# A change to a kernel

A Trainium2 kernel in raw Bass. Each change is traced through the code before it is run; then its result is given, and at the end why.

## The inputs

From the reference program:

~~~python
D_MODEL = 1024
BATCH = 1
SEQ = 512
DEPTH = 1
CHUNK = 64
NORM_EPS = 1e-6
N_HEADS_A = 4
HEAD_DIM_A = 128
KEY_DIM_A = N_HEADS_A * HEAD_DIM_A
VAL_DIM_A = N_HEADS_A * HEAD_DIM_A
CONV_WIDTH = 4
CONV_DIM = 2 * KEY_DIM_A + VAL_DIM_A
N_Q_HEADS_B = 8
N_KV_HEADS_B = 2
GQA_GROUP = N_Q_HEADS_B // N_KV_HEADS_B
HEAD_DIM_B = 64
Q_DIM_B = N_Q_HEADS_B * HEAD_DIM_B
KV_DIM_B = N_KV_HEADS_B * HEAD_DIM_B
WINDOW = 128
WINDOW_CHUNKS = WINDOW // CHUNK
IN_PROJ_WIDTHS = (CONV_DIM, VAL_DIM_A, N_HEADS_A, N_HEADS_A, Q_DIM_B, KV_DIM_B, KV_DIM_B, D_MODEL, D_MODEL)
IN_PROJ_DIM = sum(IN_PROJ_WIDTHS)
N_EXPERT_GROUPS = 4
EXPERTS_PER_GROUP = 4
N_EXPERTS = N_EXPERT_GROUPS * EXPERTS_PER_GROUP
TOP_K_IN_GROUP = 2
D_FF_EXPERT = 256
kernel_name = "hybrid_deltanet_swa_hmoe_block"
_drawn_inputs = setup_inputs
def setup_inputs(seed: int = 0) -> dict:
    key = jax.random.key(seed)
    ks = jax.random.split(key, 20)
    f32 = jnp.float32
    L = DEPTH
    def dense(k, shape, fan_in):
        return jax.random.normal(k, shape, f32) * fan_in ** -0.5
    def gain(k, shape):
        return 1.0 + 0.02 * jax.random.normal(k, shape, f32)
    dt = jnp.exp(jax.random.uniform(ks[5], (L, N_HEADS_A), f32, jnp.log(1e-3), jnp.log(1e-1)))
    return {
        "x": jax.random.normal(ks[0], (BATCH, SEQ, D_MODEL), f32),
        "norm_mix_w": gain(ks[1], (L, D_MODEL)),
        "w_in": dense(ks[2], (L, D_MODEL, IN_PROJ_DIM), D_MODEL),
        "conv_w": dense(ks[3], (L, CONV_WIDTH, CONV_DIM), CONV_WIDTH),
        "a_log": jnp.log(jax.random.uniform(ks[4], (L, N_HEADS_A), f32, 1.0, 16.0)),
        "dt_bias": dt + jnp.log(-jnp.expm1(-dt)),
        "delta_norm_w": gain(ks[6], (L, HEAD_DIM_A)),
        "sinks": 0.5 * jax.random.normal(ks[7], (L, N_Q_HEADS_B), f32),
        "w_out_a": dense(ks[8], (L, VAL_DIM_A, D_MODEL), VAL_DIM_A),
        "w_out_b": dense(ks[9], (L, Q_DIM_B, D_MODEL), Q_DIM_B),
        "w_out": dense(ks[10], (L, D_MODEL, D_MODEL), D_MODEL),
        "norm_ffn_w": gain(ks[11], (L, D_MODEL)),
        "w_router_group": dense(ks[12], (L, D_MODEL, N_EXPERT_GROUPS), D_MODEL),
        "b_router_group": 0.01 * jax.random.normal(ks[13], (L, N_EXPERT_GROUPS), f32),
        "w_router_expert": dense(ks[14], (L, D_MODEL, N_EXPERTS), D_MODEL),
        "b_router_expert": 0.01 * jax.random.normal(ks[15], (L, N_EXPERTS), f32),
        "w_gate": dense(ks[16], (L, N_EXPERTS, D_MODEL, D_FF_EXPERT), D_MODEL),
        "w_up": dense(ks[17], (L, N_EXPERTS, D_MODEL, D_FF_EXPERT), D_MODEL),
        "w_down": dense(ks[18], (L, N_EXPERTS, D_FF_EXPERT, D_MODEL), D_FF_EXPERT),
        "norm_final_w": gain(ks[19], (D_MODEL,)),
    }
def setup_inputs(seed=0):
    import zlib
    import numpy as np
    out = dict(_drawn_inputs(seed))
    spreads = {}
    factors = {'norm_mix_w': 2.678,
     'delta_norm_w': 12.297,
     'sinks': 64.0,
     'b_router_group': 54.081,
     'b_router_expert': 38.696,
     'norm_final_w': 8.067,
     'norm_ffn_w': 8.0}
    for name, (base, spread) in spreads.items():
        noise = np.random.default_rng([zlib.crc32(name.encode()), seed]).standard_normal(out[name].shape)
        drawn = base * np.exp(spread * noise) if base else spread * noise
        out[name] = __import__('jax').numpy.asarray(drawn.astype(out[name].dtype))
    for name, factor in factors.items():
        out[name] = (out[name] * factor).astype(out[name].dtype)
    return out
~~~

## The kernel

This version passes the check below. Parts that the changes do not touch are left out, as marked.

~~~python
from contextlib import ExitStack
import numpy as np
import concourse.bass as bass
from concourse import mybir
F32 = mybir.dt.float32
F32R = mybir.dt.float32r
ALU = mybir.AluOpType
ACT = mybir.ActivationFunctionType
AX = mybir.AxisListType
P = 128
D = 1024
S = 512
KT = D // P
TT = S // P
CHUNK = 64
# ... lines 16 to 19 left out
HB, DB = 8, 64
KVB = 2
GRP = HB // KVB
WIN = 2 * CHUNK
# ... lines 24 to 27 left out
NEG = -1.0e30
C_Z = CONV
C_BA = C_Z + KEYS_A
C_QB = C_BA + 2 * HA
C_KV = C_QB + HB * DB
C_GA = C_KV + 2 * KVB * DB
# ... lines 34 to 45 stand in the diff
WARM = 21
# ... lines 47 to 52 stand in the diff
UNITS = NE + OVER
SEQ = [0, 1, 2, 3]
# ... lines 55 to 64 left out
def build(nc, a, out):
# ... lines 66 to 75 left out
    with ctx:
# ... lines 77 to 89 left out
        fm = at("conv_z_F", [P, 16, S], F32, r_main)
# ... lines 91 to 93 left out
        qb = at("attn_q_F", [P, 4, S], F32, r_b)
        kb = at("attn_k_F", [P, S], F32, r_b + 4 * 4 * S)
        vb = at("attn_v_T", [P, TT, P], F32, r_b + 4 * 5 * S)
# ... lines 97 to 99 left out
        gt = [at(f"gates_F{j}", [P, 4, S], F32, o) for j, o in enumerate((r_x, r_x + 8192, r_g + 16384, r_g))]
        r_o = region(4 * TT * D + 64)
        ob_hi = at("oB_hi", [P, 4, S], F32R, r_o)
        ob_lo = at("oB_lo", [P, 4, S], F32R, r_o + 4 * 4 * S)
# ... lines 104 to 106 left out
        v_f = at("attn_v_F", [P, CHUNK + S], F32, r_o)
# ... lines 108 to 123 left out
        vs = at("attn_v_chunk_back_T", [P, TT, P], F32, r_tmp)
        bias = at("alibi_bias", [P, HB, WIN], F32, r_x)
        pb = [at(f"probs{i}", [P, GRP, WIN], F32, r_x + 4096 + 2048 * i) for i in range(4)]
        pt = at("probs_F", [P, 2, GRP, P], F32, r_x + 12288)
        low = at("chunk_low", [P, TT, HA, P], F32, r_g)
# ... lines 129 to 133 left out
        inv = at("inv", [P, TT, HA, P], F32, r_g + 16384)
        d_s, d_x, d_r, d_vn = (at(n_, [P, HA, P], F32, r_b + o) for n_, o in
# ... lines 136 to 205 left out
        ident = new("ident", [P, P])
# ... lines 207 to 212 left out
        invT = [at(f"inv_T{i}", [P, HA, P], F32, o) for i, o in enumerate((r_tmp + 12288, room))]
        mxs, nmx, esk, sms, den = ([at(f"{n_}{i}", [P, GRP], F32, room + 2048 + 64 * q + 32 * i) for i in range(2)]
# ... lines 215 to 237 left out
        before = new("earlier_tokens", [P, P])
# ... lines 239 to 259 left out
        ps = [ctx.enter_context(nc.psum_tensor(f"bank{i}", [P, S], F32)) for i in range(8)]
# ... lines 261 to 272 left out
        proj_ps, proj_evac = sem("proj_ps"), sem("proj_evac")
        side_ps, side_evac, z_done = sem("side_ps"), sem("side_evac"), sem("z_silu_done")
        conv_done, silu_done = sem("conv_done"), sem("silu_done")
        gd_abs, gd_exp, gd_ln, gates_done = sem("gd_abs"), sem("gd_exp"), sem("gd_ln"), sem("gates_done")
        sc_ps, max_done, exp_done = sem("scores_ps"), sem("max_done"), sem("probs_exp")
        normed, pt_ps, pt_done = sem("probs_normed"), sem("probsF_ps"), sem("probsF_done")
        pv_ps = sem("pv_ps")
        ob_hi_done, ob_lo_done = sem("oB_hi_done"), sem("oB_lo_done")
# ... lines 281 to 287 left out
        turn_ps, turned, lx_ps, lx_done = sem("inv_T_ps"), sem("inv_T_done"), sem("low_inv_ps"), sem("low_inv_done")
# ... lines 289 to 328 left out
        def unit_sources(u):
            r = raw[u % RING][:, :].rearrange("p (k n) -> p k n", k=KT)
# ... lines 331 to 342 stand in the diff
                    o = C_Z + 256 * v
                else:
                    o = (C_GA, C_GB)[v % 2] + 256 * ((v - 2) // 2)
                return [(r, w_in[:, :, o:o + 256])]
            if u < U_OUT:
                cs = slice(256 * (u - U_BRANCH), 256 * (u - U_BRANCH + 1))
                out_b = a["w_out_b"][0].rearrange("(g k d) n -> g d k n", g=KVB, k=GRP)
                return [(r[:, 0:4, :], a["w_out_a"][0].rearrange("(k p) n -> p k n", p=P)[:, :, cs])] + \
                       [(r[DB * g:DB * (g + 1), 4:8, :], out_b[g][:, :, cs]) for g in range(KVB)]
            n_, kh = divmod(u - U_OUT, 2)
# ... lines 353 to 362 left out
        def bc_last(ap, n):
            return ap.unsqueeze(2).broadcast_to([ap.shape[0], ap.shape[1], n])
        def head_of(part, i):
            return i // 2, 2 * part + i % 2
        def head_place(h):
            g, j = divmod(h, GRP)
            return GRP * (j // 2) + 2 * g + j % 2
# ... lines 370 to 376 stand in the diff
        def code_units(b):
            if b < EARLY:
# ... lines 379 to 387 left out
        def out_count(n_, kh, t=TT - 1):
            return (TT + 1) * n_ + (t + 2 if kh else 1)
        def wait_used(eng, v):
            if v < U_SIDE:
                eng.wait_ge(proj_ps, 2 * (v + 1))
            elif v < U_BRANCH:
                eng.wait_ge(side_ps, 2 * (v - U_SIDE + 1))
            elif v < U_OUT:
                eng.wait_ge(mg_ps, 4 * (v - U_BRANCH + 1))
            else:
                eng.wait_ge(out_used, out_count(*divmod(v - U_OUT, 2)))
# ... lines 399 to 419 left out
        def place(kind, u, half=1):
# ... lines 421 to 445 left out
            return sum(PRE_STEPS) + sum(sum(v) for v in STEPS[:m]) + sum(STEPS[m][:n_])
        def turn_back_bank(m):
# ... lines 448 to 453 stand in the diff
        def _(sp):
            for t in range(TT):
                sp.dma_start(x[:, t, :], a["x"][0, t * P:(t + 1) * P, :]).then_inc(x_in[t], 16)
            for u in range(UNITS_PRE):
# ... lines 458 to 460 left out
                for dst, src in unit_sources(u):
                    if u == 0:
                        sp.dma_start(dst[:, :, 0:P], src[:, :, 0:P]).then_inc(first_in, 16)
                        dst, src = dst[:, :, P:], src[:, :, P:]
                    sp.dma_start(dst, src).then_inc(raw_in[u % RING], 16)
                if 4 <= u < 8:
                    for r_ in range(2 * (u - 4), 2 * (u - 4) + 2):
# ... lines 468 to 474 stand in the diff
                        sp.dma_start(low_hbm[TT * HA * b:TT * HA * (b + 1), :].rearrange("c (i j) -> i c j", i=BLOCK),
                                     low[bs, :, :, bs].rearrange("p t h j -> p (t h) j")).then_inc(scratch_out, 16)
                    sp.wait_ge(scratch_out, 16 * (TT + P // BLOCK))
# ... lines 478 to 484 stand in the diff
                            c0 = BLOCK * b + HALF * half
                            p0 = 64 * half + TT * HA * b
                            sp.dma_start(inv_hbm[BLOCK * b:BLOCK * (b + 1), :, c0:c0 + HALF].rearrange("i c n -> c i n"),
                                         sub_x[p0:p0 + TT * HA, :, :]).then_inc(scratch_out, 16)
# ... lines 489 to 495 stand in the diff
                    sp.dma_start(ba_raw[:, :, :], w_in[:, :, C_BA:C_BA + 8]).then_inc(small_in, 16)
                    sp.dma_start(dtb[:, :], a["dt_bias"].to_broadcast([P, HA])).then_inc(small_in, 16)
# ... lines 498 to 548 left out
        def _(pool):
            n = [0]
            def link(ins):
                n[0] += 1
                ins.then_inc(pool_step, 1)
                pool.wait_ge(pool_step, n[0])
# ... lines 555 to 564 left out
            nc.gpsimd.tensor_scalar(negm[:, :], tri[:, :], -1.0, -NEG, ALU.add, ALU.mult).then_inc(pool_set, 1)
            nc.gpsimd.iota(dist_i[:, :], pattern=[[-1, WIN]], base=CHUNK, channel_multiplier=1).then_inc(pool_set, 1)
# ... lines 567 to 659 left out
        def _(act):
            n = [0]
            def link(ins):
                n[0] += 1
                ins.then_inc(act_step, 1)
                act.wait_ge(act_step, n[0])
            def split_hi(u):
                act.wait_ge(raw_in[u % RING], raw_value(u))
                if u >= RING:
                    wait_used(act, u - RING)
                act.activation(whi[u % RING][:, :], raw[u % RING][:, :], ACT.Copy).then_inc(hi_done, 1)
# ... lines 671 to 676 left out
            for t in range(TT):
                act.wait_ge(x_in[t], 16)
                link(act.activation(junk[:, :], x[:, t, :], ACT.Square, accum_out=ssq[:, t:t + 1]))
                act.activation(rst[:, t:t + 1], ssq[:, t:t + 1], ACT.Sqrt, scale=1.0 / D, bias=epsb[:, :]).then_inc(ssq_done, 1)
            act.wait_ge(first_in, 16)
            act.activation(kv_(whi[0])[:, 0:KT // 2, 0:P], kv_(raw[0])[:, 0:KT // 2, 0:P], ACT.Copy).then_inc(first_hi, 1)
            act.activation(kv_(whi[0])[:, KT // 2:, 0:P], kv_(raw[0])[:, KT // 2:, 0:P], ACT.Copy).then_inc(hi_done, 1)
            act.wait_ge(cols_done, 1)
            for k in range(KT):
                act.wait_ge(ht_ps, k + 1)
                act.activation(h_hi[:, k, :], ps[k][:, :], ACT.Copy, scale=cols[:, k:k + 1]).then_inc(ht_hi, 1)
            act.wait_ge(raw_in[0], raw_value(0))
            act.activation(kv_(whi[0])[:, :, P:], kv_(raw[0])[:, :, P:], ACT.Copy).then_inc(hi_done, 1)
            act.wait_ge(small_in, 96)
            act.activation(ba_hi[:, :, :], ba_raw[:, :, :], ACT.Copy).then_inc(ba_hi_done, 1)
            split_hi(1)
            def conv_silu(i):
                act.wait_ge(conv_done, i + 1)
                act.activation(fm[:, CONV_ORDER[i], :], cacc[i % 2][:, :], ACT.Silu).then_inc(silu_done, 1)
# ... lines 696 to 704 left out
            def decay_exps(t):
                act.wait_ge(dec_in, t + 1)
                act.activation(dec_l[t % 2][:, :, :], dec_l[t % 2][:, :, :], ACT.Exp, scale=-1.0).then_inc(dec_done, 1)
                act.activation(kq[:, t, :, :], kq[:, t, :, :], ACT.Exp).then_inc(dec_done, 1)
                act.activation(front[t][:, :, :], bank4(2 + t % 2), ACT.Exp).then_inc(dec_done, 1)
            for i in range(ITEMS):
                act.wait_ge(proj_ps, i + 1)
                if i < CONV_ITEMS:
                    act.wait_ge(fills_set, 3)
# ... lines 714 to 725 stand in the diff
                    conv_silu(i - 1)
                if i == 4:
                    act.wait_ge(ba_copied, 1)
                    act.activation(bta[:, :, :], ba_t[:, :, 0:HA], ACT.Sigmoid).then_inc(gates_done, 1)
                    act.activation(ealog[:, :], alog[:, :], ACT.Exp).then_inc(gd_exp, 1)
                    act.wait_ge(gd_abs, 1)
                    link(act.activation(ga3[:, :, :], ga2[:, :, :], ACT.Exp, scale=-1.0))
                    act.activation(ga2[:, :, :], ga3[:, :, :], ACT.Ln, bias=1.0).then_inc(gd_ln, 1)
                if i == 6:
                    act.wait_ge(gsum_sub, 1)
                    act.activation(gexp[:, :, :, :].rearrange("p a t h -> p a (t h)"), gsum[:, :, :], ACT.Exp).then_inc(gexp_done, 1)
                    square_sums(0)
                if i in (8, 9):
                    decay_exps(2 * i - 16)
# ... lines 740 to 787 stand in the diff
                    if f % 2:
                        split_hi(U_SIDE + f // 2 + 2)
            def inv_turned(n_):
                act.wait_ge(turn_ps, n_ + 1)
# ... lines 792 to 798 stand in the diff
            inv_turned(0)
            low_inv(0)
# ... lines 801 to 803 left out
            for m in range(TT):
# ... lines 805 to 809 left out
                act.activation(d_vn[:, :, :], bank4(6), ACT.Copy).then_inc(vn_done, 1)
                if n_ < TT:
                    low_inv(2 * n_)
# ... lines 813 to 819 stand in the diff
                for h in range(HA):
                    ins = act.activation(d_sq[:, h, :], bank4(7)[:, h, :], ACT.Square, accum_out=osq[:, h:h + 1])
# ... lines 822 to 826 left out
            side_copy(SIDE_ITEMS - 1)
            gated_hi(TT - 1)
            split_hi(U_BRANCH + 1)
            act.wait_ge(side_evac, SIDE_ITEMS)
            for j in range(4):
                act.activation(gt[j][:, :, :], gt[j][:, :, :], ACT.Sigmoid).then_inc(sg_done, 1)
                for r in range(2):
                    act.wait_ge(mul_done, 4 * j + 3 + r)
                    act.activation(m_hi[:, 2 * j + r, :], mrg[:, r, :], ACT.Copy).then_inc(mg_hi, 1)
                split_hi(U_BRANCH + 2 + j)
            for u in range(UNITS_PRE - 2, UNITS_PRE):
                split_hi(u)
            def split_expert(kind, u):
                if kind == KIND_D:
# ... lines 841 to 844 left out
                    dst = [down_home(u)[0][:, h, :] for h in range(2)]
                else:
                    if u >= 2:
                        act.wait_ge(gu_ps, u - 1)
                    dst = halves(gu_hi[u % 2], kind)
                for half in range(2):
                    slot, arrived, _ = place(kind, u, half)
                    act.wait_ge(raw_sem(u, slot), arrived)
                    act.activation(dst[half], eraw[slot][:, :], ACT.Copy).then_inc(ehi_done, 1)
            for t in range(TT):
# ... lines 855 to 862 left out
                act.activation(hf[0][:, :, t * P:(t + 1) * P], bank4(4 + t % 3), ACT.Copy).then_inc(hf_act, 1)
# ... lines 864 to 871 left out
            for t in range(TT):
# ... lines 873 to 877 left out
                act.activation(rst[:, t:t + 1], ssq[:, t:t + 1], ACT.Sqrt, scale=1.0 / D, bias=epsb[:, :]).then_inc(rms_root, 1)
# ... lines 879 to 886 left out
            act.activation(gex[:, :, :], gex[:, :, :], ACT.Exp).then_inc(choice_exp, 1)
            act.wait_ge(choice_step, ED_IN)
            act.activation(dif[:, :], dif[:, :], ACT.Exp).then_inc(choice_exp, 1)
            def split_in_hi(u):
# ... lines 891 to 893 left out
                for h in range(2):
                    act.activation(xs_hi[u % 2][:, 4 * h:4 * h + 4, :], bank4(turn_bank_of(u, h)), ACT.Copy).then_inc(xs_hi_done, 1)
# ... lines 896 to 948 left out
        def _(dve):
            n = [0]
            def link(ins):
                n[0] += 1
                ins.then_inc(dve_step, 1)
                dve.wait_ge(dve_step, n[0])
            def split_lo(u):
                s = u % RING
                dve.wait_ge(hi_done, split_count(u))
                dve.tensor_tensor(wlo[s][:, :], raw[s][:, :], whi[s][:, :].bitcast(F32), ALU.subtract).then_inc(lo_done, 1)
# ... lines 959 to 1036 left out
            def decayed_q(t):
                ts = slice(t * P, (t + 1) * P)
# ... lines 1039 to 1041 left out
                dve.tensor_tensor(fm[:, 0:HA, ts], fm[:, 0:HA, ts], front[t][:, :, :], ALU.mult).then_inc(front_done, 1)
            for i in range(ITEMS):
# ... lines 1044 to 1050 left out
                if i == 6:
# ... lines 1052 to 1054 left out
                    dve.tensor_tensor(gsum[:, 1, :], gsum[:, 2, :], gsum[:, 0, :], ALU.subtract).then_inc(gsum_sub, 1)
                    for t in range(TT):
                        row_source(t)
                if i == 7:
                    dve.wait_ge(gexp_done, 1)
                    for t in range(TT):
                        dve.wait_ge(kqs_done, t + 1)
                        dve.tensor_tensor(kd[:, t, :, :], bank4(turn_bank(t, 0)), bc_last(kds[:, t, :], P), ALU.mult).then_inc(kd_done, 1)
# ... lines 1063 to 1093 left out
                if i == 2:
                    dve.wait_ge(pool_set, DIST_SET)
                    link(dve.tensor_copy(dist[:, :], dist_i[:, :]))
                    link(dve.tensor_scalar(dist[CHUNK:, :], dist[CHUNK:, :], -float(CHUNK), None, ALU.add))
                    link(dve.scalar_tensor_tensor(dist_m[:, :], dist[:, :], -1.0, dist[:, :], ALU.mult, ALU.max))
                    for h in range(HB):
                        slope = 2.0 ** (-8.0 * (h + 1) / HB)
                        dve.tensor_scalar(bias[:, head_place(h), :], dist_m[:, :], -slope, None, ALU.mult)
                if i == 3:
                    dve.wait_ge(ba_copied, 1)
                    for t in range(TT):
# ... lines 1105 to 1160 stand in the diff
                dve.wait_ge(v_ps, n_ + 1)
                dve.tensor_tensor(d_v[n_ % 2][:, :, :], bank4(5), bc_last(bv[:, n_, :], P), ALU.mult).then_inc(v_done, 1)
            def level(n_, wide):
                dve.wait_ge(turned, n_ + 1)
                dve.wait_ge(e_ps, 2 * n_ + wide + 1)
                b = 64 if wide else BLOCK
                for q in range(0, P, 2 * b):
                    lo_, up = slice(q, q + b), slice(q + b, q + 2 * b)
                    if not wide:
                        dve.tensor_scalar(inv[up, n_, :, lo_], bank4(4)[up, :, lo_], -1.0, None, ALU.mult)
                    ins = dve.tensor_scalar(invT[n_ % 2][lo_, :, up], bank4(3)[lo_, :, up], -1.0, None, ALU.mult)
                ins.then_inc(level_done, 1)
            def gated_lo(m):
                dve.wait_ge(oa_hi_done, m + 1)
                ts = slice(m * P, (m + 1) * P)
                dve.tensor_tensor(oa_lo[:, :, ts], d_of[:, :, :], oa_hi[:, :, ts].bitcast(F32), ALU.subtract).then_inc(oa_lo_done, 1)
# ... lines 1177 to 1186 left out
            for m in range(TT):
# ... lines 1188 to 1215 left out
                dve.tensor_tensor(d_on[:, :, :], bank4(7), bc_last(ors[:, :], P), ALU.mult).then_inc(on_done, 1)
# ... lines 1217 to 1222 left out
            for j in range(4):
                for r in range(4):
# ... lines 1225 to 1228 left out
                    if r < 2:
                        dve.tensor_tensor(prod[:, h, :], gt[j][:, g_, :], branch_bank(j, r)[:, :], ALU.mult).then_inc(mul_done, 1)
# ... lines 1231 to 1242 left out
            def split_expert_lo(kind, u, halves_=(0, 1)):
                for half in halves_:
                    slot, _, count = place(kind, u, half)
                    dve.wait_ge(ehi_done, count)
                    if kind == KIND_D:
                        dst, hi = down_home(u)[1][:, half, :], down_home(u)[0][:, half, :]
                    else:
                        dst, hi = halves(gu_lo[u % 2], kind)[half], halves(gu_hi[u % 2], kind)[half]
# ... lines 1251 to 1488 left out
        def _(pe):
# ... lines 1490 to 1539 left out
            def k_products(t, q):
                ts = slice(t * P, (t + 1) * P)
# ... lines 1542 to 1545 left out
            for i in range(ITEMS):
# ... lines 1547 to 1557 left out
                if i >= 2:
                    pe.wait_ge(proj_evac, i - 1)
                bank = ps[i % 2]
# ... lines 1561 to 1619 left out
            at_step = [0]
            def side(steps):
                for _ in range(steps):
                    f, k = divmod(at_step[0], KT)
                    at_step[0] += 1
                    u = U_SIDE + f // 2
                    hi, lo = kv_(whi[u % RING]), kv_(wlo[u % RING])
                    cs = slice(P * (f % 2), P * (f % 2 + 1))
                    if k == 0:
                        pe.wait_ge(lo_done, split_count(u))
                        if f >= 2:
                            pe.wait_ge(side_evac, f - 1)
                    ins = three(side_bank(f)[:, :], hi[:, k, cs], lo[:, k, cs], h_hi[:, k, :], h_lo[:, k, :],
# ... lines 1633 to 1687 stand in the diff
                ins.then_inc(turn_ps, 1)
            def v_turn(n_):
# ... lines 1690 to 1721 stand in the diff
            for m in range(TT):
                ts = slice(m * P, (m + 1) * P)
                n_ = m + 1
                more = n_ < TT
                if m:
                    pe.wait_ge(s_done, m)
                    for h in range(HA):
                        ins = pe.matmul(bank4(6)[:, h, :], fm[:, HA + h, ts], d_s[:, h, :], start=True, stop=True)
                    ins.then_inc(ks_ps, 1)
                side(STEPS[m][0])
# ... lines 1732 to 1736 left out
                side(STEPS[m][1])
                pe.wait_ge(level_done, 2 * m + 2)
# ... lines 1739 to 1745 stand in the diff
                ins.then_inc(vn_ps, 1)
                if m:
                    pe.wait_ge(on_done, m)
                    for h in range(HA):
# ... lines 1750 to 1756 stand in the diff
                    pe.wait_ge(v_done, n_ + 1)
                    for h in range(HA):
# ... lines 1759 to 1765 left out
                        pe.wait_ge(oaf_done, m)
                    inv_add(n_, 0)
# ... lines 1768 to 1774 stand in the diff
                side(STEPS[m][5])
                pe.wait_ge(on_done, m + 1)
                for h in range(HA):
                    ins = pe.transpose(bank4(turn_back_bank(m))[:, h, :], d_on[:, h, :], ident[:, :])
                ins.then_inc(oat_ps, 1)
            assert at_step[0] == SIDE_ITEMS * KT
            for j in range(4):
                u = U_BRANCH + j
                hi, lo = kv_(whi[u % RING]), kv_(wlo[u % RING])
                pe.wait_ge(lo_done, split_count(u))
                for r in range(4):
                    cs = slice(P * (r % 2), P * (r % 2 + 1))
                    xh, xl = (ob_hi, ob_lo) if r < 2 else (oa_hi, oa_lo)
                    if j == 0 and r == 2:
                        pe.wait_ge(oa_lo_done, TT)
                    if j == 1:
                        pe.wait_ge(side_evac, SIDE_ITEMS)
# ... lines 1792 to 1798 left out
            def residual_turn(half, t):
# ... lines 1800 to 1805 left out
                for k in range(4):
                    c0 = P * (4 * half + k)
# ... lines 1808 to 1821 left out
            for n_ in range(2):
                for kh in range(2):
# ... lines 1824 to 1829 left out
                    for t in range(TT):
                        ts = slice(t * P, (t + 1) * P)
# ... lines 1832 to 1866 left out
            def row_codes(b):
                pe.wait_ge(hot_done, b + 1)
                u0, n_u = code_units(b)
                for u in range(u0, u0 + n_u):
                    c0 = (u - u0) * (TT if b < EARLY else 2 * TT)
# ... lines 1872 to 1977 left out
~~~

## The check

Each version is built for the chip and then run in the instruction-level simulator with its race detector on. The run must end, and the outputs must be finite and agree with the reference within bounds. A version can fail by a data race, a semaphore race, a deadlock, NaN or inf, wrong values, a read of memory that it has not written, or a refusal by the build. The simulator fills memory that was never written with NaN and refuses most reads of bytes that still belong to an earlier tile. The race detector takes semaphore waits and drains, with what follows from them, as order. Queue order serves between TensorE's matmuls and transposes, except in the row-tile case below; on another engine it does not order a compute instruction's write after an earlier compute instruction's read, whatever the distance. It also counts as data races, when nothing orders them, two engines on one PSUM bank and 32-partition quadrant, reads included; two matmuls from different row tiles of one tiling mode into one bank and quadrant; and two Pool instructions in which different Q7 cores both read or both write the same 16 partitions, the cores being counted from each operand's start partition. A wait on an engine's compute instruction covers its earlier compute instructions. Most reads of SBUF or PSUM bytes last written under another tensor's name are refused, padding included.

## Change 1, to the kernel above

~~~diff
--- before.py
+++ after.py
@@ -34,12 +34,15 @@
 C_GB = C_GA + D
 U = 2048
 RING = 2
-U_SIDE = 9
-U_BRANCH = U_SIDE + 2 + 8
+U_SIDE = 8
+U_Z = U_SIDE + 1
+U_BRANCH = U_Z + 2 + 8
 U_OUT = U_BRANCH + 4
 UNITS_PRE = U_OUT + 4
 ITEMS = 2 * U_SIDE
+Q_SIDE = 2
 Z_ITEMS = KEYS_A // P
+EARLY_SIDE = Q_SIDE + Z_ITEMS
 SIDE_ITEMS = 2 * (U_BRANCH - U_SIDE)
 CONV_ITEMS = CONV // P
 CONV_ORDER = [4, 5, 6, 7, 0, 1, 2, 3, 8, 9, 10, 11]
@@ -47,6 +50,9 @@
 BLOCK = 32
 HALF = BLOCK // 2
 PRE_STEPS = (4, 4, 4, 4, 4)
+ATTN_STEPS = ((3, 6), (2, 3), (3, 3), (2, 3), (2, 3), (2, 3), (2, 3), (2, 2), (2, 2))
+SIDE_COPIED = (1, 3, 4, 6)
+SIDE_SPLIT = (2, 6)
 STEPS = ((4, 4, 6, 4, 4, 4), (4, 4, 6, 4, 4, 4), (4, 4, 6, 4, 4, 4), (4, 2, 4, 6, 6, 8))
 KIND_G, KIND_U, KIND_D = 0, 1, 2
 OVER = 2 * S // P - 1
@@ -331,12 +337,12 @@
             if u < 6:
                 c0 = P * CONV_ORDER[2 * u]
                 return [(r, w_in[:, :, c0:c0 + 256])]
-            if u < 8:
+            if 6 < u <= U_SIDE:
                 q = w_in[:, :, C_QB:C_QB + HB * DB].rearrange("p k (g j c) -> p k j g c", g=KVB, j=GRP)
-                return [(r[:, :, 128 * i + 64 * g:128 * i + 64 * g + 64], q[:, :, 2 * (u - 6) + i, g, :])
+                return [(r[:, :, 128 * i + 64 * g:128 * i + 64 * g + 64], q[:, :, 2 * (u - 7) + i, g, :])
                         for i in range(2) for g in range(KVB)]
             if u < U_BRANCH:
-                v = u - U_SIDE
+                v = u - U_Z
                 if v < 0:
                     o = C_KV
                 elif v < 2:
@@ -370,7 +376,7 @@
         def bank4(i):
             return ps[i][:, :].rearrange("p (h c) -> p h c", h=4)
         def side_bank(f):
-            return ps[f % 2 + (6 if f < Z_ITEMS else 0)]
+            return ps[f % 2 + (6 if f < EARLY_SIDE else 0)]
         def branch_bank(j, r):
             return ps[4 * ((j + 1) % 2) + r]
         EARLY = 5
@@ -448,6 +454,11 @@
             return 4 if m < TT - 1 else 2
         def kq_bank(t):
             return (6, 7, 4, 5)[t]
+        def value_bank(v):
+            return ps[4 + v % 2][:, 0:2 * P].rearrange("p (j q) -> p j q", j=2)
+        def out_b_at(tile, v):
+            part, m = divmod(v, TT)
+            return tile[:, 2 * part:2 * part + 2, m * P:(m + 1) * P]
         def turn_bank(t, q):
             return (4, 5, 2, 3)[t] if q else (2, 3, 6, 7)[t]
         @block.sync
@@ -468,7 +479,7 @@
                         for half in range(2):
                             sp.dma_start(o_rows[P * r_:P * (r_ + 1), S * half:S * (half + 1)],
                                          sub_t[:, :, :].rearrange("p i c -> p (i c)")).then_inc(slots_out, 16)
-                if u == U_SIDE - 1:
+                if u == U_SIDE:
                     sp.wait_ge(low_done, TT)
                     for b in range(P // BLOCK):
                         bs = slice(BLOCK * b, BLOCK * (b + 1))
@@ -478,7 +489,7 @@
                     for half in range(2):
                         sp.dma_start(sub_l[64 * half:64 * half + 64, :, :].rearrange("p i j -> p (i j)"),
                                      low_hbm[:, :]).then_inc(low_in, 16)
-                if u == U_SIDE + 3:
+                if u == U_Z + 3:
                     sp.wait_ge(pool_set, SUB_DONE)
                     for half in range(2):
                         for b in range(P // BLOCK):
@@ -489,7 +500,7 @@
                     sp.wait_ge(scratch_out, 16 * (TT + 3 * (P // BLOCK)))
                     sp.wait_ge(front_done, TT)
                     sp.dma_start(inv[:, :, :, :].rearrange("p t h c -> p (t h) c"), inv_hbm[:, :, :]).then_inc(inv_in, 16)
-                if u == U_SIDE + 4:
+                if u == U_Z + 4:
                     sp.dma_start(rw_raw[:, :, 0:NG], a["w_router_group"][0].rearrange("(k p) n -> p k n", k=KT)).then_inc(x2_in, 16)
                     sp.dma_start(rw_raw[:, :, NG:], a["w_router_expert"][0].rearrange("(k p) n -> p k n", k=KT)).then_inc(x2_in, 16)
                 if u == 1:
@@ -714,12 +725,12 @@
                     if i >= 2:
                         act.wait_ge(conv_done, i - 1)
                     act.activation(xpad[i % 2][:, 3:3 + S], ps[i % 2][:, :], ACT.Copy).then_inc(proj_evac, 1)
-                elif i < 16:
-                    act.activation(qb[:, i - 12, :], ps[i % 2][:, :], ACT.Copy).then_inc(proj_evac, 1)
-                elif i == 16:
+                elif i == 12:
                     act.activation(kb[:, :], ps[i % 2][:, :], ACT.Copy).then_inc(proj_evac, 1)
+                elif i == 13:
+                    act.activation(v_f[:, CHUNK:], ps[i % 2][:, :], ACT.Copy).then_inc(proj_evac, 1)
                 else:
-                    act.activation(v_f[:, CHUNK:], ps[i % 2][:, :], ACT.Copy).then_inc(proj_evac, 1)
+                    act.activation(qb[:, i - 14, :], ps[i % 2][:, :], ACT.Copy).then_inc(proj_evac, 1)
                 if i % 2 == 1 and i < ITEMS - 1:
                     split_hi((i - 1) // 2 + 2)
                 if 1 <= i <= CONV_ITEMS:
@@ -740,48 +751,49 @@
                     decay_exps(2 * i - 15)
                 if i == 11:
                     square_sums(1)
+            split_hi(U_Z)
             act.wait_ge(vt_ps, 1)
             act.activation(vb[:, :, :], bank4(4), ACT.Copy).then_inc(vb_done, 1)
             act.activation(vs[:, :, :], bank4(5), ACT.Copy).then_inc(vb_done, 1)
             def side_copy(f):
                 act.wait_ge(side_ps, f + 1)
-                if f < Z_ITEMS:
-                    dst = fm[:, CONV_ITEMS + f, :]
+                if f < Q_SIDE:
+                    dst = qb[:, 2 + f, :]
+                elif f < EARLY_SIDE:
+                    dst = fm[:, CONV_ITEMS + f - Q_SIDE, :]
                 else:
-                    dst = gt[(f - Z_ITEMS) // 4][:, (f - Z_ITEMS) % 4, :]
+                    dst = gt[(f - EARLY_SIDE) // 4][:, (f - EARLY_SIDE) % 4, :]
                 act.activation(dst, side_bank(f)[:, :], ACT.Copy).then_inc(side_evac, 1)
-            def probs_exp(a_):
-                v, b = a_ % 4, a_ % 2
-                act.wait_ge(max_done, a_ + 1)
+            def probs_exp(v):
+                b = v % 2
+                act.wait_ge(max_done, v + 1)
                 for h in range(GRP):
-                    act.activation(pb[v][:, h, :], pb[v][:, h, :], ACT.Exp, bias=nmx[b][:, h:h + 1],
+                    act.activation(pb[v % 4][:, h, :], pb[v % 4][:, h, :], ACT.Exp, bias=nmx[b][:, h:h + 1],
                                    accum_out=sms[b][:, h:h + 1])
                 act.activation(esk[b][:, :], esk[b][:, :], ACT.Exp).then_inc(exp_done, 1)
-            def probs_turned(a_):
-                act.wait_ge(pt_ps, a_ + 1)
-                if a_ >= 2:
-                    act.wait_ge(pv_ps, a_ // 2)
-                act.activation(pt[:, a_ % 2, :, :], bank4(2 + a_ % 2), ACT.Copy).then_inc(pt_done, 1)
+            def probs_turned(v):
+                act.wait_ge(pt_ps, v + 1)
+                if v >= 2:
+                    act.wait_ge(pv_ps, v - 1)
+                act.activation(pt[:, v % 2, :, :], bank4(2 + v % 2), ACT.Copy).then_inc(pt_done, 1)
+            def out_hi(v):
+                act.wait_ge(pv_ps, v + 1)
+                act.activation(out_b_at(ob_hi, v), value_bank(v), ACT.Copy).then_inc(ob_hi_done, 1)
             probs_exp(0)
-            probs_exp(1)
-            split_hi(U_SIDE + 1)
-            for m in range(TT):
-                for part in range(2):
-                    a_ = 2 * m + part
-                    probs_turned(a_)
-                    if a_ + 2 < 2 * TT:
-                        probs_exp(a_ + 2)
-                    if a_ in (0, 2, 4):
-                        side_copy(a_ // 2)
-                    if a_ == 4:
-                        split_hi(U_SIDE + 2)
-                act.wait_ge(pv_ps, m + 1)
-                act.activation(ob_hi[:, :, m * P:(m + 1) * P], bank4(4 + m % 2), ACT.Copy).then_inc(ob_hi_done, 1)
-            side_copy(Z_ITEMS - 1)
-            split_hi(U_SIDE + 3)
-            copied = [Z_ITEMS]
+            side_copy(0)
+            for v in range(2 * TT):
+                probs_turned(v)
+                if v + 1 < 2 * TT:
+                    probs_exp(v + 1)
+                out_hi(v)
+                if v in SIDE_COPIED:
+                    side_copy(1 + SIDE_COPIED.index(v))
+                if v in SIDE_SPLIT:
+                    split_hi(U_Z + 1 + SIDE_SPLIT.index(v))
+            side_copy(EARLY_SIDE - 1)
+            copied = [EARLY_SIDE]
             def side_copies(steps):
-                while KT * (copied[0] + 1 - Z_ITEMS) <= steps:
+                while KT * (copied[0] + 1 - EARLY_SIDE) <= steps:
                     f = copied[0]
                     copied[0] += 1
                     side_copy(f)
@@ -792,7 +804,11 @@
                 act.activation(invT[n_ % 2][:, :, :], bank4(2), ACT.Copy).then_inc(turned, 1)
             def low_inv(c):
                 act.wait_ge(lx_ps, c + 1)
-                act.activation(d_x[:, :, :], bank4(2), ACT.Copy).then_inc(lx_done, 1)
+                if c % 2:
+                    act.activation(d_x[0:64, :, 64:], bank4(2)[0:64, :, 64:], ACT.Copy).then_inc(lx_done, 1)
+                else:
+                    act.activation(d_x[0:64, :, 0:64], bank4(2)[0:64, :, 0:64], ACT.Copy)
+                    act.activation(d_x[64:, :, 64:], bank4(2)[64:, :, 64:], ACT.Copy).then_inc(lx_done, 1)
             def gated_hi(m):
                 act.wait_ge(oaf_done, m + 1)
                 act.activation(oa_hi[:, :, m * P:(m + 1) * P], d_of[:, :, :], ACT.Copy).then_inc(oa_hi_done, 1)
@@ -813,7 +829,7 @@
                 if m:
                     gated_hi(m - 1)
                 else:
-                    act.wait_ge(side_evac, Z_ITEMS)
+                    act.wait_ge(side_evac, EARLY_SIDE)
                     act.activation(fm[:, CONV_ITEMS:, :], fm[:, CONV_ITEMS:, :], ACT.Silu).then_inc(z_done, 1)
                 side_copies(steps_at(m, 3))
                 act.wait_ge(o_ps, m + 1)
@@ -1105,56 +1121,56 @@
                         ins = dve.tensor_tensor(ga1[:, t, :], ba_t[:, t, HA:], dtb[:, :], ALU.add)
                     link(ins)
                     dve.scalar_tensor_tensor(ga2[:, :, :], ga1[:, :, :], -1.0, ga1[:, :, :], ALU.mult, ALU.max).then_inc(gd_abs, 1)
-            for v in range(2):
-                ins = dve.memset(pb[v][0:CHUNK, :, 0:CHUNK], NEG)
-            link(ins)
-            def score_max(a_):
-                m, part, v, b = a_ // 2, a_ % 2, a_ % 4, a_ % 2
+            link(dve.memset(pb[0][0:CHUNK, :, 0:CHUNK], NEG))
+            def score_max(v):
+                part, m = divmod(v, TT)
+                p_, b = pb[v % 4], v % 2
                 sink = sinkb[:, :].rearrange("p (g a j) -> p a g j", g=KVB, a=2)[:, part, :, :]
                 by_group = lambda tile: tile[:, :].rearrange("p (g j) -> p g j", g=KVB)
-                dve.wait_ge(sc_ps, m + 1)
-                if a_ >= 2:
-                    dve.wait_ge(normed, a_ - 1)
-                if a_ >= 4:
-                    dve.wait_ge(pt_ps, a_ - 3)
+                if v >= 4:
+                    dve.wait_ge(pt_ps, v - 3)
+                if v == TT:
+                    link(dve.memset(p_[0:CHUNK, :, 0:CHUNK], NEG))
+                dve.wait_ge(sc_ps, v + 1)
+                if v >= 2:
+                    dve.wait_ge(normed, v - 1)
                 for g in range(KVB):
-                    bank = bank4(g)[:, 2 * part:2 * part + 2, :]
+                    bank = bank4(g)[:, 0:2, :]
                     hs = GRP * part + 2 * g
                     for rows_, c0 in (((slice(0, CHUNK), CHUNK), (slice(CHUNK, P), 0)) if not m else ((slice(0, P), 0),)):
-                        ins = dve.scalar_tensor_tensor(pb[v][rows_, 2 * g:2 * g + 2, c0:], bank[rows_, :, c0:], DB ** -0.5,
+                        ins = dve.scalar_tensor_tensor(p_[rows_, 2 * g:2 * g + 2, c0:], bank[rows_, :, c0:], DB ** -0.5,
                                                        bias[rows_, hs:hs + 2, c0:], ALU.mult, ALU.add)
                 link(ins)
-                link(dve.tensor_reduce(mxs[b][:, :], pb[v][:, :, :], AX.X, ALU.max))
+                link(dve.tensor_reduce(mxs[b][:, :], p_[:, :, :], AX.X, ALU.max))
                 link(dve.tensor_tensor(by_group(mxs[b]), by_group(mxs[b]), sink, ALU.max))
                 dve.tensor_scalar(nmx[b][:, :], mxs[b][:, :], -1.0, None, ALU.mult)
                 dve.tensor_tensor(by_group(esk[b]), sink, by_group(mxs[b]), ALU.subtract).then_inc(max_done, 1)
-            def probs_norm(a_):
-                v, b = a_ % 4, a_ % 2
-                dve.wait_ge(exp_done, a_ + 1)
+            def probs_norm(v):
+                p_, b = pb[v % 4], v % 2
+                dve.wait_ge(exp_done, v + 1)
                 link(dve.tensor_tensor(den[b][:, :], sms[b][:, :], esk[b][:, :], ALU.add))
                 link(dve.reciprocal(den[b][:, :], den[b][:, :]))
-                dve.tensor_tensor(pb[v][:, :, :], pb[v][:, :, :], bc_last(den[b][:, :], WIN), ALU.mult).then_inc(normed, 1)
-            def out_lo(m):
-                dve.wait_ge(ob_hi_done, m + 1)
-                ts = slice(m * P, (m + 1) * P)
-                dve.tensor_tensor(ob_lo[:, :, ts], bank4(4 + m % 2), ob_hi[:, :, ts].bitcast(F32), ALU.subtract).then_inc(ob_lo_done, 1)
+                dve.tensor_tensor(p_[:, :, :], p_[:, :, :], bc_last(den[b][:, :], WIN), ALU.mult).then_inc(normed, 1)
+            def out_lo(v):
+                dve.wait_ge(ob_hi_done, v + 1)
+                dve.tensor_tensor(out_b_at(ob_lo, v), value_bank(v), out_b_at(ob_hi, v).bitcast(F32),
+                                  ALU.subtract).then_inc(ob_lo_done, 1)
             score_max(0)
             score_max(1)
-            for a_ in range(2 * TT):
-                probs_norm(a_)
-                if a_ == 0:
-                    split_lo(U_SIDE + 1)
-                if a_ == 6:
-                    split_lo(U_SIDE + 2)
-                if a_ >= 2 and a_ % 2 == 0:
-                    out_lo(a_ // 2 - 1)
-                if a_ + 2 < 2 * TT:
-                    score_max(a_ + 2)
-            out_lo(TT - 1)
-            split_lo(U_SIDE + 3)
-            split = [Z_ITEMS]
+            probs_norm(0)
+            for v in range(2 * TT):
+                if v + 2 < 2 * TT:
+                    score_max(v + 2)
+                if v + 1 < 2 * TT:
+                    probs_norm(v + 1)
+                out_lo(v)
+                if v == 0:
+                    split_lo(U_Z)
+                if v in SIDE_SPLIT:
+                    split_lo(U_Z + 1 + SIDE_SPLIT.index(v))
+            split = [EARLY_SIDE]
             def side_splits(steps):
-                while KT * (split[0] + 2 - Z_ITEMS) <= steps:
+                while KT * (split[0] + 2 - EARLY_SIDE) <= steps:
                     split_lo(U_SIDE + split[0] // 2 + 2)
                     split[0] += 2
             def v_beta(n_):
@@ -1633,55 +1649,62 @@
                                 k == 0, k == KT - 1)
                     if k == KT - 1:
                         ins.then_inc(side_ps, 1)
-            pe.wait_ge(proj_evac, ITEMS)
+            pe.wait_ge(proj_evac, 14)
             pe.wait_ge(front_done, TT)
             for t in range(TT):
                 pe.transpose(bank4(4)[:, t, :], v_f[:, CHUNK + t * P:CHUNK + (t + 1) * P], ident[:, :])
             for t in range(TT):
                 ins = pe.transpose(bank4(5)[:, t, :], v_f[:, t * P:(t + 1) * P], ident[:, :])
             ins.then_inc(vt_ps, 1)
-            def scores(m):
-                if m:
-                    pe.wait_ge(max_done, 2 * m)
-                for j in range(GRP):
+            def scores(v):
+                part, m = divmod(v, TT)
+                if v:
+                    pe.wait_ge(max_done, v)
+                else:
+                    pe.wait_ge(proj_evac, ITEMS)
+                if part:
+                    pe.wait_ge(side_evac, Q_SIDE)
+                for j in range(2):
                     for g in range(KVB):
                         d = slice(DB * g, DB * (g + 1))
                         for half in range(2):
                             q0 = m * P + CHUNK * half
                             k0 = max(0, q0 - CHUNK)
                             ins = pe.matmul(bank4(g)[CHUNK * half:CHUNK * (half + 1), j, k0 - (q0 - CHUNK):],
-                                            qb[d, j, q0:q0 + CHUNK], kb[d, k0:q0 + CHUNK], start=True, stop=True)
+                                            qb[d, 2 * part + j, q0:q0 + CHUNK], kb[d, k0:q0 + CHUNK], start=True, stop=True)
                 ins.then_inc(sc_ps, 1)
-            def probs_turn(a_):
-                pe.wait_ge(normed, a_ + 1)
-                if a_ >= 2:
-                    pe.wait_ge(pt_done, a_ - 1)
+            def probs_turn(v):
+                pe.wait_ge(normed, v + 1)
+                if v >= 2:
+                    pe.wait_ge(pt_done, v - 1)
                 for h in range(GRP):
-                    ins = pe.transpose(bank4(2 + a_ % 2)[:, h, :], pb[a_ % 4][:, h, :], ident[:, :])
+                    ins = pe.transpose(bank4(2 + v % 2)[:, h, :], pb[v % 4][:, h, :], ident[:, :])
                 ins.then_inc(pt_ps, 1)
-            def weigh_values(m):
-                pe.wait_ge(pt_done, 2 * m + 2)
+            def weigh_values(v):
+                m = v % TT
+                pe.wait_ge(pt_done, v + 1)
                 pe.wait_ge(vb_done, 2)
-                if m >= 2:
-                    pe.wait_ge(ob_lo_done, m - 1)
+                if v >= 2:
+                    pe.wait_ge(ob_lo_done, v - 1)
                 for half in range(2):
                     qs_ = slice(CHUNK * half, CHUNK * (half + 1))
                     for g in range(KVB):
                         d = slice(DB * g, DB * (g + 1))
-                        o = ps[4 + m % 2][d, :].rearrange("p (a j q) -> p a j q", a=2, j=2)[:, :, :, qs_]
-                        ins = pe.matmul(o, (vb if half else vs)[:, m, d], pt[:, :, 2 * g:2 * g + 2, qs_], start=True, stop=True)
+                        ins = pe.matmul(value_bank(v)[d, :, qs_], (vb if half else vs)[:, m, d], pt[:, v % 2, 2 * g:2 * g + 2, qs_],
+                                        start=True, stop=True)
                 ins.then_inc(pv_ps, 1)
             scores(0)
-            side(8)
-            for m in range(TT):
-                if m + 1 < TT:
-                    scores(m + 1)
-                probs_turn(2 * m)
-                side(3)
-                probs_turn(2 * m + 1)
-                side(2)
-                weigh_values(m)
-                side(1)
+            side(ATTN_STEPS[0][0])
+            scores(1)
+            side(ATTN_STEPS[0][1])
+            for v in range(2 * TT):
+                if v + 2 < 2 * TT:
+                    scores(v + 2)
+                probs_turn(v)
+                side(ATTN_STEPS[1 + v][0])
+                weigh_values(v)
+                side(ATTN_STEPS[1 + v][1])
+            assert at_step[0] == EARLY_SIDE * KT
             def inv_turn(n_):
                 for h in range(HA):
                     ins = pe.transpose(bank4(2)[:, h, :], inv[:, n_, h, :], ident[:, :])
@@ -1690,32 +1713,41 @@
                 for h in range(HA):
                     ins = pe.transpose(bank4(5)[:, h, :], fm[:, 2 * HA + h, n_ * P:(n_ + 1) * P], ident[:, :])
                 ins.then_inc(v_ps, 1)
-            def low_inverse(n_):
+            def half_tile(q):
+                return slice(P // 2 * q, P // 2 * (q + 1))
+            def low_inverse(n_, wide):
                 for h in range(HA):
-                    ins = pe.matmul(bank4(2)[:, h, :], low[:, n_, h, :], invT[n_ % 2][:, h, :], start=True, stop=True)
+                    for q in range(1 if wide else 2):
+                        rows_ = half_tile(1 if wide else q)
+                        ins = pe.matmul(bank4(2)[half_tile(q), h, rows_], low[rows_, n_, h, half_tile(q)],
+                                        invT[n_ % 2][rows_, h, rows_], start=True, stop=True)
                 ins.then_inc(lx_ps, 1)
             def inv_add(n_, wide):
                 pe.wait_ge(lx_done, 2 * n_ + wide + 1)
                 if not wide:
                     for h in range(HA):
-                        pe.matmul(bank4(4)[:, h, :], d_x[:, h, :], inv[:, n_, h, :], start=True, stop=True)
+                        for q in range(2):
+                            d = half_tile(q)
+                            pe.matmul(bank4(4)[d, h, d], d_x[d, h, d], inv[d, n_, h, d], start=True, stop=True)
                 for h in range(HA):
-                    ins = pe.matmul(bank4(3)[:, h, :], inv[:, n_, h, :], d_x[:, h, :], start=True, stop=True)
+                    for q in range(1 if wide else 2):
+                        d, cs = half_tile(q), half_tile(1 if wide else q)
+                        ins = pe.matmul(bank4(3)[d, h, cs], inv[d, n_, h, d], d_x[d, h, cs], start=True, stop=True)
                 ins.then_inc(e_ps, 1)
             pe.wait_ge(inv_in, 16)
             pe.wait_ge(pt_done, 2 * TT)
             inv_turn(0)
             side(PRE_STEPS[0] // 2)
-            pe.wait_ge(ob_lo_done, TT)
+            pe.wait_ge(ob_lo_done, 2 * TT)
             v_turn(0)
             side(PRE_STEPS[0] - PRE_STEPS[0] // 2)
             pe.wait_ge(turned, 1)
-            low_inverse(0)
+            low_inverse(0, 0)
             side(PRE_STEPS[1])
             inv_add(0, 0)
             side(PRE_STEPS[2])
             pe.wait_ge(level_done, 1)
-            low_inverse(0)
+            low_inverse(0, 1)
             side(PRE_STEPS[3])
             inv_add(0, 1)
             side(PRE_STEPS[4])
@@ -1739,7 +1771,7 @@
                 if m:
                     pe.wait_ge(r_done, m)
                 else:
-                    pe.wait_ge(side_evac, Z_ITEMS)
+                    pe.wait_ge(side_evac, EARLY_SIDE)
                 src = d_r if m else d_v[0]
                 for h in range(HA):
                     ins = pe.matmul(bank4(6)[:, h, :], invT[m % 2][:, h, :], src[:, h, :], start=True, stop=True)
@@ -1750,7 +1782,7 @@
                         pe.matmul(bank4(7)[:, h, :], fm[:, h, ts], d_s[:, h, :], start=h == 0, stop=False)
                 if more:
                     pe.wait_ge(turned, n_ + 1)
-                    low_inverse(n_)
+                    low_inverse(n_, 0)
                 side(STEPS[m][2])
                 pe.wait_ge(vn_done, m + 1)
                 if more:
@@ -1768,7 +1800,7 @@
                 side(STEPS[m][3])
                 if more:
                     pe.wait_ge(level_done, 2 * n_ + 1)
-                    low_inverse(n_)
+                    low_inverse(n_, 1)
                 side(STEPS[m][4])
                 if more:
                     inv_add(n_, 1)
~~~

### Trace

1. The hunks in order.
 - Constants: `U_SIDE` 9 to 8, new `U_Z` = 9, `ITEMS` 18 to 16, `Q_SIDE` = 2, `EARLY_SIDE` = 6, new step tables.
 - `unit_sources`: key/value unit moves to u = 6, queries to 7 and 8.
 - `side_bank`: banks 6 and 7 for f < 6.
 - Helpers `value_bank` (banks 4, 5) and `out_b_at`.
 - SP: scratch triggers renamed.
 - ACT item loop: destinations of i = 12 to 15.
 - ACT attention: `split_hi(U_Z)`, `side_copy`, `probs_exp`, `probs_turned`, `out_hi`, `SIDE_SPLIT`.
 - ACT `low_inv` copies half tiles; its z wait is renamed.
 - DVE attention: scores, norms, `out_lo`, `split_lo` placement.
 - PE attention: `scores`, `probs_turn`, `weigh_values`, side steps.
 - PE inverse: 64-row products into banks 2, 3, 4.
 - PE z wait and `low_inverse` arguments.

2. Units and items. At u = 6 the test `6 < u` is false, so v = -3 and `o = C_KV`. Units 7 and 8 give query pairs 0,1 and 2,3; units 9 and 10 give z. `U_BRANCH` is 9 + 10 = 19, as before. Items 12 and 13 are key and value; items 14 and 15 are queries 0 and 1. Side items 0 and 1 (unit 8) fill `qb[:, 2 + f, :]`, items 2 to 5 fill z, and items 6 to 21 the 16 gates. The destinations agree.

3. Step totals. `ATTN_STEPS` sums to 9+5+6+5+5+5+5+4+4 = 48 = 6 * 8, so the new assert holds. `PRE_STEPS` adds 20 and `STEPS` 26*3+30 = 108; 48+128 = 176 = 22 * 8.

4. SP triggers. `u == U_SIDE` is u = 8, `U_Z + 3` is 12, `U_Z + 4` is 13: the absolute units are unchanged.

5. Does the second half of the queries arrive before use? Scores v = 4 is issued at PE v = 2 and waits `side_evac` 2. Copy 0 follows `probs_exp(0)`; copy 1 ends ACT v = 1. Copy 1 needs `side_ps` 2, given at step 16; PE reaches 17 in v = 1's first side call. Closed by `pe.wait_ge(side_evac, Q_SIDE)`.

6. Score and probability reuse. `scores(v)` overwrites banks 0 and 1 after `max_done` v, so `score_max(v-1)` has read them. Only `pb[0]` needs the NEG block at v = 0; at v = 4 it is refilled after `pt_ps` 1. `pt[:, v % 2]` is rewritten after `pv_ps` v-1, so the product of v-2 is complete. Banks 4 and 5 are rewritten after `ob_lo_done` v-1. In `scores` the two row groups g write different banks. These close.

7. Attention order for a cycle. DVE runs max 0, max 1, norm 0, then at v = 0 max 2, norm 1, out_lo 0, `split_lo(9)`. ACT runs exp 0, copy 0, turned 0, exp 1, out_hi 0. PE runs scores 2 (`max_done` 2), turn 0, weigh 0. Each wait is met. In a middle trip, f = 4 starts at step 32 in v = 4: it wants `side_evac` 3 (ACT v = 3) and unit 10's low part (DVE v = 2). At v = 6, `split_hi(11)` needs `side_ps` 4, which is step 32. The last copy, `side_copy(5)`, needs `side_ps` 6, step 48. No cycle inside this block.

8. Half-tile products. In the narrow level, q = 0 uses rows 0-63 and writes partitions 0-63, and q = 1 uses rows 64-127 and writes 64-127; the two row tiles never share a quadrant. The wide product uses rows 64-127 and writes partitions 0-63 of bank 2, after `lx_done` and `level_done` have been waited on. `d_x` is written in both diagonal halves before the narrow `inv_add`, and in `[0:64, :, 64:]` before the wide one. `level` reads 32-blocks inside the written half tiles, and for wide only `bank4(3)[0:64, :, 64:]`. The dropped blocks multiply zeros, and invT's update keeps its signs. Closed.

9. Which units are split, and when? This needs a count, since removed blocks held `split_hi(U_SIDE + 3)` and `split_lo(U_SIDE + 3)`.
 - Old ACT: the item loop ended at i = 15 with unit 9; then 10, 11, and `split_hi(U_SIDE + 3)` = 12; then `side_copies` at f = 5 gave 9 + 2 + 2 = 13.
 - New ACT: `i < ITEMS - 1` stops at i = 13, `split_hi((13-1)//2+2)` = 8. Then `split_hi(U_Z)` = 9. `SIDE_SPLIT` has two entries, so `U_Z + 1 + index` gives 10 and 11. After `side_copy(EARLY_SIDE - 1)` there is no split. `side_copies` starts with f = 6, which is even and splits nothing; f = 7 gives `U_SIDE + f // 2 + 2` = 8 + 3 + 2 = 13.
 Unit 12 has no high split in the printed lines.

10. DVE likewise: `split_lo` 9 at v = 0, 10 at v = 2, 11 at v = 6. `side_splits` then starts with `split = [6]`, giving 8 + 3 + 2 = 13. The old `split_lo(U_SIDE + 3)` = 12 has gone here too. Could left-out lines supply unit 12? In the previous sequence the printed calls 9 or 10 to 13 left no gap, and the diff shows all alterations, so a hidden call for unit 12 would have been a duplicate.

11. Consequence at PE. Side items 6 and 7 use unit 11, and item 8 uses 8 + 4 = unit 12. `PRE_STEPS` reaches 16 after its fourth entry, so `side(PRE_STEPS[4])` opens item 8 with `pe.wait_ge(lo_done, split_count(12))`. The body of `split_count` is left out; the visible increments (two high splits for unit 0, one per later unit) make it advance one per unit. With unit 11 the last low split, `lo_done` is one short.

12. Can the split of 13 fill that count instead? ACT copies item 7 and runs `split_hi(13)`, whose used-wait is unit 11's `side_ps` 8, already met. That brings `hi_done` to `split_count(12)`. DVE's `split_lo(13)` waits `hi_done` >= `split_count(13)`, one more. The next high split is 14, after copy 9, needing `side_ps` 10. PE cannot finish item 8, so `side_ps` stays at 8. PE waits for DVE, DVE for ACT, ACT for PE. Nothing else printed raises either count.

13. Remaining doubt: `kb` and `v_f` are now written at i = 12 and 13 rather than 16 and 17. Other tenants of `r_b` and `r_o` are partly in left-out lines, so an earlier race there cannot be settled.

14. Forecast: the scores, values and half-tile inverse hold as traced. Weight unit 12 is skipped by both split engines, and the cycle in step 12 exists on every schedule. A hang is expected when PE opens side item 8; a race from the earlier `kb` and `v_f` writes is only possible.

Verdict before the run: it deadlocks (chance of passing: 4 in 100).

### Result

The version deadlocked.

~~~text
DeadlockException: Deadlock detected!
simulate(): machine quiescent with 16 timeline(s) still parked — deadlock:
  Core 0: DVE waits for ACT, ACT waits for PE, PE waits for DVE.
  Core 0: DVE is stuck at I-3
~~~

## Trying a fix

Steps 9 to 12 found this fault. The message's ring is step 12's: DVE waits for ACT on `hi_done`, ACT for PE, PE for DVE on `lo_done`. The line `DVE is stuck at I-3` is cut. Both splits of unit 12, `U_Z + 3`, must return where `U_SIDE + 3` stood.

~~~diff
--- before.py
+++ after.py
@@ -792,4 +792,5 @@
                     split_hi(U_Z + 1 + SIDE_SPLIT.index(v))
             side_copy(EARLY_SIDE - 1)
+            split_hi(U_Z + 3)
             copied = [EARLY_SIDE]
             def side_copies(steps):
@@ -1169,4 +1170,5 @@
                 if v in SIDE_SPLIT:
                     split_lo(U_Z + 1 + SIDE_SPLIT.index(v))
+            split_lo(U_Z + 3)
             split = [EARLY_SIDE]
             def side_splits(steps):
~~~

Units 9 to 13 are then split once each on both engines, in order. `split_hi(12)` waits for unit 10's use, `side_ps` 6, which step 48 of the side work has given without any later split. `lo_done` then covers side item 8, and later counts line up again. The remaining risk is a second fault behind the hang, likely only in left-out lines: the earlier writes of `kb` and `v_f`, or waits still using old counts. Chance of passing: 85 in 100.

The patched version passed the check.

The run confirms that one high and one low split of unit 12 are enough for this check; the patched version was not run on a chip. The patch cures the fault: it adds the missing work, not a wait to hide it, and gives up no part of the change. The two insertions were not tested apart. The message names engines only: the semaphores given for its ring come from the trace, and the order of the calls of ACT and DVE at that point stands partly in left-out lines. The remaining risk that the forecast put in left-out lines was a guess; no such fault appeared.

## Why change 1 failed

The rule is that both engines split every unit that PE uses, with as many increments as `split_count` expects (unit 0 has two high ones); it comes from the code, where the consumer waits for a running count. Before the change, `split_hi(U_SIDE + 3)` and `split_lo(U_SIDE + 3)` filled the seam between the attention block and the later formula. A chip would hang too, since the Trainium skill's page on debugging hangs names unsatisfiable semaphore waits as a cause (not run).

The trace in hindsight. The forecast was right, and by the real cause. Steps 9 and 10 decided it by listing the units that each engine splits; steps 11 and 12 turned the gap into the reported cycle, and they hold on recount. Step 11 rests on the left-out body of `split_count`, inferred from the visible increments. Step 10 argues from the continuous old sequence that no hidden call splits unit 12, and the repair agrees. Step 13's doubt, the earlier writes of `kb` and `v_f`, is settled for the simulator by the patched version, which keeps them and passes.

To carry over. When a change renumbers units that several loops split between them, list every unit that each producer engine handles, across the seam between a table-driven loop and the formula that follows it, and compare the list with the units the consumer waits for.
